# A change to a kernel

A Trainium2 kernel in raw Bass. Each change is traced through the code before it is run; then its result is given, and at the end why.

## The inputs

From the reference program:

~~~python
D_MODEL = 1024
BATCH = 1
SEQ = 256
DEPTH = 2
CHUNK = 64
N_META = 16
EPS = 1e-6
GLA_HEADS = 4
GLA_DV = D_MODEL // 2 // GLA_HEADS
GLA_DK = GLA_DV // 2
GLA_LOWRANK = 16
GLA_TAU = 16.0
FOX_DH = 64
FOX_HEADS = D_MODEL // 2 // FOX_DH
Q_BLOCK = 128
FORGET_BIAS_INIT = 4.0
D_FF = 128 * (-(-8 * D_MODEL // (3 * 128)))
CONV_W = 3
GLA_WIDTH = GLA_HEADS * GLA_DV
FOX_WIDTH = FOX_HEADS * FOX_DH
MIX_WIDTH = GLA_WIDTH + FOX_WIDTH
IN_SIZES = (GLA_HEADS * GLA_DK, GLA_HEADS * GLA_DK, GLA_WIDTH, GLA_WIDTH, GLA_LOWRANK,
            FOX_WIDTH, FOX_WIDTH, FOX_WIDTH, FOX_HEADS)
N_IN = sum(IN_SIZES)
DEPTH_2 = 1
ATTN_HEADS = 8
ATTN_KV_HEADS = 2
ATTN_HEAD_DIM = 64
Q_PER_KV = ATTN_HEADS // ATTN_KV_HEADS
WINDOW = 128
ATTN_BLOCK = WINDOW
ATTN_WIDTH = ATTN_HEADS * ATTN_HEAD_DIM
KV_WIDTH = ATTN_KV_HEADS * ATTN_HEAD_DIM
HGRN_HEADS = 4
HGRN_KEY_DIM = 128
HGRN_VAL_DIM = 128
HGRN_WIDTH = HGRN_HEADS * HGRN_VAL_DIM
HGRN_KEY_WIDTH = HGRN_HEADS * HGRN_KEY_DIM
def setup_inputs(seed=0):
    out = dict(first_inputs(seed))
    for name, value in second_inputs(seed + 1).items():
        if name != "x":
            out[name + "_2"] = value
    return out
def setup_inputs(seed=0):
    import zlib
    import numpy as np
    out = dict(_drawn_inputs(seed))
    spreads = {}
    factors = {'gla_norm': 2.797,
     'ln1_pre_2': 4.45,
     'ln1_post_2': 8.0,
     'ln2_post_2': 36.013,
     'attn_sinks_2': 21.648,
     'attn_out_norm_2': 5.398,
     'hgrn_lb_2': 8.0,
     'hgrn_out_norm_2': 8.0,
     'b_router_group_2': 3.673,
     'b_router_expert_2': 6.757}
    for name, (base, spread) in spreads.items():
        noise = np.random.default_rng([zlib.crc32(name.encode()), seed]).standard_normal(out[name].shape)
        drawn = base * np.exp(spread * noise) if base else spread * noise
        out[name] = __import__('jax').numpy.asarray(drawn.astype(out[name].dtype))
    for name, factor in factors.items():
        out[name] = (out[name] * factor).astype(out[name].dtype)
    return out
~~~

## The kernel

This version passes the check below. Parts that the changes do not touch are left out, as marked.

~~~python
from contextlib import ExitStack
import concourse.bass as bass
from concourse import mybir
F32 = mybir.dt.float32
F32R = mybir.dt.float32r
BF16 = mybir.dt.bfloat16
I32 = mybir.dt.int32
U32 = mybir.dt.uint32
ALU = mybir.AluOpType
ACT = mybir.ActivationFunctionType
AX_X = mybir.AxisListType.X
P = 128
DEPTH = 2
META = 16
T = 272
T2 = 256
D = 1024
KT = D // P
EPS = 1e-6
DFF = 2816
# ... lines 21 to 26 stand in the diff
HG_C = 32
NEXP = 32
OVER = 3
NBLK = NEXP + OVER
# ... lines 31 to 33 left out
SCORE_AT = [0, META, 2 * META + P]
HG_BANK = [5, 7]
HEADS = [0, 4, 1, 5, 2, 6, 3, 7]
CW = 256
# ... lines 38 to 41 left out
IN_AT = {"gq": 0, "gk": 256, "gv": 512, "gr": 1024, "glr": 1536, "fq": 1552, "fk": 2064, "fv": 2576, "ff": 3088}
IN_ORDER = [("fk", 0), ("fq", 0), ("fv", 0), ("fk", 1), ("fq", 1), ("fv", 1),
            ("gk", 0), ("gv", 0), ("gv", 1), ("gr", 0), ("gr", 1), ("gq", 0)]
# ... lines 45 to 47 left out
UP_FROM = [0] * (DEPTH - 1) + [META - 2]
DOWN_FROM = [0] * (DEPTH - 1) + [META]
# ... lines 50 to 52 left out
    at = 0
# ... lines 54 to 62 left out
def gemm_groups():
    out = []
    for l in range(DEPTH):
        out += [("in", l, i) for i in range(len(IN_ORDER))]
# ... lines 67 to 73 left out
def bank_pairs():
    pair, prev, last = {}, {}, {}
# ... lines 76 to 78 left out
        pair[kind, l, i], prev[kind, l, i] = b, last.get(b)
        last[b] = (kind, l, i)
# ... lines 81 to 100 left out
        self.sem, self.order, self.known = sem, order, known
# ... lines 102 to 104 left out
    def event(self, *key):
        self.order.append(self.flat(key))
        return 1
    def after(self, *key):
        return 1 if self.known is None else self.known[self.flat(key)] + 1
def build(nc, A, out, spread, known):
    orders = {}
    with ExitStack() as ctx:
        def sem(name):
            return ctx.enter_context(nc.semaphore(name))
        def signal(name):
            orders[name] = []
            numbers = None if known is None else {k: n for n, k in enumerate(known[name])}
            return Signal(sem("s_" + name), orders[name], numbers)
        top = [-(-nc.sbuf_base // 64) * 64]
        def sb(name, shape, dt=F32, at=None):
            n = 2 if dt == BF16 else 4
            for s in shape[1:]:
                n *= s
            if at is None:
                off, top[0] = top[0], top[0] + -(-n // 32) * 32
            else:
                off, at[0] = at[0], at[0] + -(-n // 32) * 32
                assert at[0] <= at[1], name
            return nc.alloc_sbuf_tensor_at(name, list(shape), dt, offset=off)
# ... lines 130 to 150 left out
        ident, ones_1 = sb("ident", [P, P]), sb("ones_1", [P, P])
        ones_d, ones_v, ones_a, ones_f = (sb(n, [P, P]) for n in ("ones_d", "ones_v", "ones_a", "ones_f"))
        after = sb("after", [P, P])
# ... lines 154 to 159 left out
        sel = sb("sel", [72, FOX_H], F32R)
# ... lines 161 to 183 left out
        late_end = top[0]
        glr1 = sb("glr1", [17, T])
        negc = sb("negc", [72, T], F32R)
# ... lines 187 to 196 stand in the diff
        Pq = sb("Pq", [P, 2, 3, T], at=m)
        m = [pq_at + 4 * 6 * T, late_end]
        part_sum = sb("part_sum", [P, 2, T], at=m)
# ... lines 200 to 209 left out
        m = [ada_at, ada_at + 2 * 8 * CW * 4]
# ... lines 211 to 252 left out
        ps = [ctx.enter_context(nc.psum_tensor(f"ps{i}", [P, 512], F32)) for i in range(8)]
        SUM = ps[7][:, 64:64 + T]
# ... lines 255 to 273 left out
        s_logged = signal("logged")
# ... lines 275 to 295 left out
        s_turned = signal("turned")
        s_pv = signal("pv")
# ... lines 298 to 314 left out
        s_gla_e = signal("gla_e")
# ... lines 316 to 330 left out
        s_drained_act = signal("drained_act")
# ... lines 332 to 346 left out
        s_rec2 = signal("rec2")
        s_routed = signal("routed")
        s_r = signal("r")
# ... lines 350 to 356 stand in the diff
        s_prob = signal("prob")
        s_ke = signal("ke")
        s_ke_copied = signal("ke_copied")
        s_va = signal("va")
        s_a_copied = signal("a_copied")
        s_pt2 = signal("pt2")
        s_prob2 = signal("prob2")
        s_drained_dve = signal("drained_dve")
# ... lines 365 to 398 left out
        def pair(g):
            return PAIR[g]
        ACT_DRAINS = {"gv", "gr", "fv", "fq", "fh", "qh", "gh", "ka", "qa", "ih"}
        def drained(eng, g):
            kind, l, i = g
            if kind in ("out", "down"):
                eng.wait_ge(s_xt.sem, s_xt.after("o" if kind == "out" else "d", l, 2 * i + 1))
            elif kind == "up":
                eng.wait_ge(s_convolved.sem, s_convolved.after(l, i))
            elif kind == "out2":
                eng.wait_ge(s_mixout.sem, s_mixout.after(2 * i + 1))
            else:
                name = (IN_ORDER if kind == "in" else IN2_ORDER)[i][0]
                if name in ACT_DRAINS or name == "gq":
                    eng.wait_ge(s_drained_act.sem, s_drained_act.after(g))
                if name not in ACT_DRAINS:
                    eng.wait_ge(s_drained_dve.sem, s_drained_dve.after(g))
# ... lines 416 to 434 left out
        def pieces(n):
# ... lines 436 to 458 left out
            if kind == "out2":
                cs = slice(CW * i, CW * (i + 1))
# ... lines 461 to 546 left out
        def stat_average(pe, key, i):
# ... lines 548 to 553 left out
            elif i == first and no:
# ... lines 555 to 557 left out
                else:
                    pe.wait_ge(s_logged.sem, s_logged.after(STATS[other][0]))
# ... lines 560 to 567 left out
        def stat_root(act, key):
# ... lines 569 to 574 left out
            act.activation(r, sum_bank(key)[:, 0:w], ACT.Ln, bias=epst[:, 0:1]).then_inc(s_logged.sem, s_logged.event(key))
            act.wait_ge(s_logged.sem, s_logged.after(key))
# ... lines 577 to 611 left out
        def gemm(pe, g, xkey, w, tokens=False, c0=0, order=range(8), between=None):
            if PREV[g]:
                drained(pe, PREV[g])
            b = pair(g)
            js = range(3 if g[0] == "down" else 1)
            k = 0
            for j in js:
                n = CHUNK_NO[(g, j)]
                pe.wait_ge(s_w_lo.sem, s_w_lo.after(CHUNKS[n]))
                h, lo = whi[SLOT[n]], wlo[SLOT[n]]
                nk = k_tiles(n)
                k0 = DOWN_K[j][0] if g[0] == "down" else 0
                fresh = xkey is not None and g[2] == 0
                if g[0] == "down" and g[2] == 0:
                    pe.wait_ge(s_h_lo.sem, s_h_lo.after(g[1], k0 + nk - 1))
                xa, xb = (hhi, hlo) if g[0] == "down" else (xhi, xlo)
                if tokens:
                    tiles = [(ps[b + 1][:, 0:CW], 0), (ps[b][:, 0:CW], META), (ps[b][:, CW:2 * CW], META + P)] \
                        if w == T else [(ps[b][:, 0:CW], 0), (ps[b][:, CW:2 * CW], P)]
                    for no_, (dst, t0) in enumerate(tiles):
                        for k in range(8):
                            if fresh and no_ == 0:
                                pe.wait_ge(s_x_lo.sem, s_x_lo.after(xkey, k))
                            a = slice(t0, t0 + P)
                            mm = product(pe, dst, xa[:, k, a], xb[:, k, a], h[:, k, :], lo[:, k, :], k == 0, k == 7)
                            n_ = len(tiles)
                            if between is not None and (8 * no_ + k) % n_ == n_ - 1:
                                between((8 * no_ + k) // n_)
                else:
                    for at, k in enumerate(order[:nk]):
                        if fresh:
                            pe.wait_ge(s_x_lo.sem, s_x_lo.after(xkey, k))
                        for mt in range(2):
                            c = slice(mt * P, mt * P + P)
                            mm = product(pe, ps[b + mt][:, c0:w], h[:, k, c], lo[:, k, c], xa[:, k0 + k, c0:w],
                                         xb[:, k0 + k, c0:w], at == 0 and j == js[0], at == nk - 1 and j == js[-1])
                        if between is not None:
                            between(k)
                mm.then_inc(s_w_used.sem, s_w_used.event(CHUNKS[n]))
# ... lines 651 to 714 left out
        def _(pool):
# ... lines 716 to 728 left out
            pool.memset(ones_d[:, :], 1.0 / D).then_inc(s_consts.sem, s_consts.event("ident"))
# ... lines 730 to 808 left out
        def _(act):
            def drain(g, dst, src, func=ACT.Copy, last=True, **k):
                i = act.activation(dst, src, func, **k)
                if last:
                    i.then_inc(s_drained_act.sem, s_drained_act.event(g))
            for dst, src in row_dmas[1::2]:
                act.dma_start(dst, src).then_inc(s_prm, 16)
            for l in range(DEPTH):
# ... lines 817 to 834 left out
                def probabilities(s):
                    act.wait_ge(s_nmax.sem, s_nmax.after(l, s, 2))
                    if s >= 2:
                        act.wait_ge(s_turned.sem, s_turned.after(l, s - 2))
                    for q, (q0, qn) in enumerate(TOK):
                        c = s * 3 + q
                        act.activation(Pq[0:qn, s % 2, q, 0:q0 + qn], ps[4][0:qn, SCORE_AT[q]:SCORE_AT[q] + q0 + qn], ACT.Exp, bias=nmx[0:qn, c:c + 1], accum_out=psm[0:qn, c:c + 1]).then_inc(s_pexp.sem, s_pexp.event(l, s, q))
                def turned_copy(h):
# ... lines 843 to 849 stand in the diff
                def mix_hi(k):
                    act.wait_ge(s_mixed.sem, s_mixed.after(l, k))
                    x_hi(act, ("mix", l), k, XN[:, k, :], T)
                for i, (name, h) in enumerate(IN_ORDER):
                    g = ("in", l, i)
                    s = i - 2
                    b = pair(g)
                    full, mt = la[:, 1:3, :].rearrange("p t n -> p (t n)"), la[0:META, 0, :]
# ... lines 858 to 867 stand in the diff
                    elif name == "gr":
                        for t in range(2):
                            drain(g, grT[:, 2 + t, :], ps[b + t][:, 0:T], ACT.Silu, last=(t == 1))
                        act.wait_ge(s_drained_act.sem, s_drained_act.after(("in", l, 9)))
# ... lines 872 to 874 left out
                    elif name == "fq":
                        for t in range(2):
                            drain(g, fqT[:, 2 * h + t, :], ps[b + t][:, 0:T], ACT.Copy, last=(t == 1), scale=0.125)
# ... lines 878 to 881 left out
                    if i == 0:
# ... lines 883 to 889 left out
                        act.activation(negc[64:72, :], fc, ACT.Copy).then_inc(s_fl_steps.sem, s_fl_steps.event("hi", l))
                    if i == 1:
                        act.wait_ge(s_z.sem, s_z.after(l))
                        act.activation(full, ps[6][:, :], ACT.Abs)
                        act.activation(mt, ps[7][0:META, 64:320], ACT.Abs).then_inc(s_z_steps.sem, s_z_steps.event("za", l))
# ... lines 895 to 900 left out
                    if i == 2:
                        act.wait_ge(s_gla_d.sem, s_gla_d.after(l))
                        act.activation(kd[:, 1:3, :].rearrange("p t n -> p (t n)"), ps[6][:, :], ACT.Exp, scale=1 / 16.0)
                        act.activation(kd[0:META, 0, :], ps[7][0:META, 64:320], ACT.Exp, scale=1 / 16.0)
                        act.activation(dec[:, :], ps[7][:, 340:348], ACT.Exp, scale=1 / 16.0).then_inc(s_gla_e.sem, s_gla_e.event(l))
                    if 0 <= s < FOX_H:
# ... lines 907 to 912 stand in the diff
                        turned_copy(s)
                product_done(act, ("in", l, 11))
                mix_hi(4)
                drain(("in", l, 11), gqT[:, 1, :], ps[pair(("in", l, 11)) + 1][:, 0:T], ACT.Copy, scale=0.125)
# ... lines 917 to 941 left out
                for i in range(FT + 2):
                    if i >= FT:
                        split_hi(act, CHUNK_NO[(("up", l, FT - 1), 0)] + 2 + i - FT)
                    if i < FT:
# ... lines 946 to 950 left out
                        for t in range(2):
                            f = i + FT * t
                            o = act.activation(cv[:, i % 2, t, c0:T], ps[pair(g) + t][:, c0:T], ACT.Identity,
# ... lines 954 to 960 left out
                    if i >= 2:
                        act.wait_ge(s_hidden.sem, s_hidden.after(l, i - 2))
                        act.activation(hhi[:, i - 2, c0:T], hf[:, i % 2, c0:T], ACT.Copy).then_inc(s_h_hi.sem, s_h_hi.event(l, i - 2))
# ... lines 964 to 978 left out
            act.activation(RS(("n3",)), RS(("n3",)), ACT.Ln, bias=epst[:, 0:1]).then_inc(s_logged.sem, s_logged.event(("n3",)))
            act.wait_ge(s_logged.sem, s_logged.after(("n3",)))
# ... lines 981 to 995 left out
            def turned_copy2(s):
# ... lines 997 to 999 left out
                act.activation(PT2[:, s % 2, :], ps[4][:, 0:384], ACT.Copy).then_inc(s_pt2.sem, s_pt2.event(s))
# ... lines 1001 to 1007 left out
            def hgrn_root(p):
                act.wait_ge(s_averaged.sem, s_averaged.after(("h", p), 0))
                act.activation(two(bb, p), ps[2 + p][:, :], ACT.Ln, bias=epst[:, 0:1]).then_inc(s_logged.sem, s_logged.event(("h", p)))
                act.wait_ge(s_logged.sem, s_logged.after(("h", p)))
# ... lines 1012 to 1016 left out
            for i, (name, h) in enumerate(IN2_ORDER):
# ... lines 1018 to 1026 left out
                if name == "ka":
                    drain(g, kaT[:, :], ps[b][:, 0:T2], last=False)
                    drain(g, vaT[:, :], ps[b + 1][:, 0:T2])
                elif name == "qa":
                    for t in range(2):
                        drain(g, qaT[:, 2 * h + t, :], ps[b + t][:, 0:T2], ACT.Copy, last=(t == 1), scale=0.125)
                elif name == "ih":
                    drain(g, ih[:, :, CW * h:CW * h + CW], ps[b][:, :].rearrange("p (t n) -> p t n", t=2))
                elif name == "gh":
                    for t in range(2):
                        drain(g, gh[:, 2 * h + t, :], ps[b + t][:, 0:T2], ACT.Copy if h == 0 else ACT.Silu, last=(t == 1))
                else:
                    dst, func = (fh, ACT.Sigmoid) if name == "fh" else (qh, ACT.Silu)
                    if h == 0:
                        for t in range(2):
                            drain(g, dst[:, t, :], ps[b + t][:, 0:T2], last=(t == 1))
                    else:
                        act.wait_ge(s_drained_act.sem, s_drained_act.after(("in2", 0, 2 if name == "fh" else 7)))
                        act.activation(two(dst, 0), two(dst, 0), func)
                        for t in range(2):
                            drain(g, dst[:, 2 + t, :], ps[b + t][:, 0:T2], func, last=(t == 1))
# ... lines 1048 to 1065 left out
                if i == 9:
# ... lines 1067 to 1070 left out
                    act.wait_ge(s_drained_act.sem, s_drained_act.after(g))
                    act.activation(two(gh, 0), two(gh, 0), ACT.Silu).then_inc(s_drained_act.sem, s_drained_act.event("gate"))
# ... lines 1073 to 1092 left out
            for h in range(2):
                for t in range(2):
                    act.wait_ge(s_htk.sem, s_htk.after(h, t))
                    act.activation(htk_hi[:, t, 512 * h:512 * h + 512], ps[2 * t + h][:, :], ACT.Copy).then_inc(s_htk_hi.sem, s_htk_hi.event(h, t))
            split_hi(act, EXPERTS_AT + 2)
            for k in range(KT):
                act.wait_ge(s_sorted.sem, s_sorted.after(k, 0))
                act.activation(Xs_hi[:, k, 0:SLOTS], ps[2 * (k % 4)][:, :], ACT.Copy).then_inc(s_xs_hi.sem, s_xs_hi.event(k))
# ... lines 1101 to 1104 left out
            def take_hi(b):
# ... lines 1106 to 1114 left out
                act.activation(xs_hi[:, b % 2, :, :], Xs_hi[:, :, bass.ds(at, P)].bitcast(F32), ACT.Copy).then_inc(s_slot_hi.sem, s_slot_hi.event(b))
            take_hi(0)
            take_hi(1)
            for b in range(NBLK + 1):
                if b >= 1:
# ... lines 1120 to 1122 left out
                    act.activation(hut_hi[:, (b - 1) % 2, :, :].rearrange("p j n -> p (j n)"), ps[2 + (b - 1) % 2][:, 0:256], ACT.Copy).then_inc(s_hut_hi.sem, s_hut_hi.event(b - 1))
# ... lines 1124 to 1134 left out
                if b >= 1:
# ... lines 1136 to 1138 left out
                    act.activation(Yb[:, (b - 1) % 2, 0:512], ps[4 + 2 * ((b - 1) % 2)][:, :], ACT.Copy).then_inc(s_y_left.sem, s_y_left.event(b - 1))
            act.preload_act_table_set("natural_log_exp_and_others")
            for t in range(2):
                act.wait_ge(s_yl[t], 32)
                act.wait_ge(s_tail_dve.sem, s_tail_dve.after("gates"))
                act.activation(yl[:, t, 0, :], yl[:, t, 0, :], ACT.Copy, scale=rt[:, t, 107:108]).then_inc(s_tail_act.sem, s_tail_act.event("tail_a", t))
# ... lines 1145 to 1151 left out
        def _(dve):
# ... lines 1153 to 1158 left out
            for l in range(DEPTH):
# ... lines 1160 to 1171 left out
                split_lo(dve, CHUNK_NO[(("in", l, 0), 0)] + 1)
                def maxima(s):
                    dve.wait_ge(s_scores.sem, s_scores.after(l, s))
                    for q, (q0, qn) in enumerate(TOK):
                        c = s * 3 + q
                        dve.tensor_reduce(nmx[0:qn, c:c + 1], ps[4][0:qn, SCORE_AT[q]:SCORE_AT[q] + q0 + qn], AX_X,
                                          ALU.max, negate=True).then_inc(s_nmax.sem, s_nmax.event(l, s, q))
                def meta_copy(h):
# ... lines 1180 to 1186 stand in the diff
                        dve.wait_ge(s_pexp.sem, s_pexp.after(l, s, q))
                        dve.reciprocal(pri[0:qn, c:c + 1], psm[0:qn, c:c + 1]).then_inc(s_recip.sem, s_recip.event(l, s, q))
                    for q, (q0, qn) in enumerate(TOK):
                        c = s * 3 + q
                        dve.wait_ge(s_recip.sem, s_recip.after(l, s, q))
                        v = Pq[0:qn, s % 2, q, 0:q0 + qn]
                        dve.tensor_scalar(v, v, pri[0:qn, c:c + 1], None, ALU.mult).then_inc(s_prob.sem, s_prob.event(l, s, q))
                def fox_out(j):
                    dve.wait_ge(s_pv.sem, s_pv.after(l, 2 * j + 1))
# ... lines 1196 to 1214 left out
                for i, (name, h) in enumerate(IN_ORDER):
                    g = ("in", l, i)
                    s = i - 2
                    b = pair(g)
                    if i == 10:
                        for c in range(2):
                            state(c)
                    if 0 <= s < FOX_H:
                        maxima(s)
# ... lines 1224 to 1231 stand in the diff
                        for t in range(2):
# ... lines 1233 to 1238 stand in the diff
                                dve.tensor_copy(sel[r0:r0 + 8, :], ident[r0:r0 + 8, r0:r0 + 8])
                        dve.wait_ge(s_small_glr.sem, s_small_glr.after(l))
                        dve.tensor_copy(glr1[0:16, :], ps[6][0:16, 0:T]).then_inc(s_glr.sem, s_glr.event(l))
# ... lines 1242 to 1249 left out
                    if i == 1:
                        split_lo(dve, CHUNK_NO[(g, 0)] + 2)
                        dve.wait_ge(s_z_steps.sem, s_z_steps.after("zc", l))
                        full, mt = la[:, 1:3, :].rearrange("p t n -> p (t n)"), la[0:META, 0, :]
                        dve.scalar_tensor_tensor(full, ps[6][:, :], 0.0, full, ALU.min, ALU.subtract)
                        dve.scalar_tensor_tensor(mt, ps[7][0:META, 64:320], 0.0, mt, ALU.min, ALU.subtract).then_inc(s_la.sem, s_la.event(l))
# ... lines 1256 to 1272 stand in the diff
                        fox_norm((i - 5) // 2)
                    ada_pieces(dve, l, "in", i)
                    if i == 10:
                        for c in range(2, 5):
                            state(c)
# ... lines 1278 to 1291 left out
                def residual(kind, tag, i, last_chunk):
# ... lines 1293 to 1299 left out
                    for t in range(2):
                        c0 = DOWN_FROM[l] if kind == "down" else 0
                        o = dve.tensor_tensor(XT[:, 2 * i + t, c0:T], ps[pair(g) + t][:, c0:T], XT[:, 2 * i + t, c0:T], ALU.add)
# ... lines 1303 to 1316 left out
                for i in range(FT + 2):
                    if i >= FT:
                        split_lo(dve, CHUNK_NO[(("up", l, FT - 1), 0)] + 2 + i - FT)
                    if i < FT:
# ... lines 1321 to 1324 left out
                        for t in range(2):
                            dve.scalar_tensor_tensor(cv[:, s, t, c0 + 1:T], ps[pair(g) + t][:, c0:T - 1], col("conv_w", (l * 3 + 1) * 2 * FT + i + FT * t), cv[:, s, t, c0 + 1:T], ALU.mult, ALU.add).then_inc(s_tap1.sem, s_tap1.event(l, i, t))
# ... lines 1327 to 1362 left out
            for k in range(KT):
                dve.scalar_tensor_tensor(XT[:, k, META:T], XT[:, k, META:T], col("final_norm", k), RS(("nf",)), ALU.mult, ALU.mult).then_inc(s_xt.sem, s_xt.event(("f",), k))
            dve.wait_ge(s_xt.sem, s_xt.after(("f",), KT - 1))
            def modulated(key, n_, sh):
                dve.wait_ge(s_gsc.sem, s_gsc.after())
                dve.wait_ge(s_rooted.sem, s_rooted.after(key))
                for i in range(KT + 2):
                    if i < KT:
                        dve.scalar_tensor_tensor(XN[:, i, 0:T2], XT[:, i, META:T], gsc[:, n_, i:i + 1], RS(key), ALU.mult, ALU.mult).then_inc(s_scaled_n.sem, s_scaled_n.event(key, i))
# ... lines 1372 to 1433 left out
            def hgrn_gate(h):
                dve.wait_ge(s_scaled2.sem, s_scaled2.after(h))
                if h < 2:
                    dve.wait_ge(s_drained_act.sem, s_drained_act.after("gate"))
                else:
                    dve.wait_ge(s_drained_act.sem, s_drained_act.after(("in2", 0, 10)))
# ... lines 1440 to 1442 left out
            for i, (name, h) in enumerate(IN2_ORDER):
# ... lines 1444 to 1458 left out
                if i == 3:
                    dve.wait_ge(s_drained_act.sem, s_drained_act.after(g))
# ... lines 1461 to 1470 left out
                if i == 8:
                    dve.wait_ge(s_drained_act.sem, s_drained_act.after(g))
# ... lines 1473 to 1530 left out
            def post_norm(key, n_, tag):
                dve.wait_ge(s_rooted.sem, s_rooted.after(key))
                for i in range(KT + 1):
# ... lines 1534 to 1539 left out
                    dve.tensor_tensor(XT[:, k, META:T], XT[:, k, META:T], XN[:, k, 0:T2], ALU.add).then_inc(s_xt.sem, s_xt.event((tag,), k))
# ... lines 1541 to 1546 left out
            for k in range(KT):
                dve.scalar_tensor_tensor(XN[:, k, 0:T2], XT[:, k, META:T], gsc[:, 2, k:k + 1], RS(("n5",)), ALU.mult, ALU.mult).then_inc(s_scaled_n.sem, s_scaled_n.event(("n5",), k))
# ... lines 1549 to 1559 left out
            def row_of(n, src, cs):
                r(dve.tensor_copy(inv[:, cs], src))
                r(dve.tensor_scalar(skip[:, cs], inv[:, cs], 0.0, 1.0e6, ALU.is_equal, ALU.mult))
                dve.scalar_tensor_tensor(dest[:, cs], inv[:, cs], -1.0, skip[:, cs], ALU.add, ALU.add).then_inc(s_dest.sem, s_dest.event(n))
# ... lines 1564 to 1626 left out
            for h in range(2):
                for t in range(2):
                    dve.wait_ge(s_htk_hi.sem, s_htk_hi.after(h, t))
                    cs = slice(512 * h, 512 * h + 512)
                    dve.tensor_tensor(htk_lo[:, t, cs], ps[2 * t + h][:, :], htk_hi[:, t, cs].bitcast(F32), ALU.subtract).then_inc(s_htk_lo.sem, s_htk_lo.event(h, t))
# ... lines 1632 to 1711 left out
            for t in range(2):
                dve.wait_ge(s_tail_act.sem, s_tail_act.after("tail_rt", t))
                for h in range(2):
                    if t == 0:
                        dve.wait_ge(s_gain.sem, s_gain.after(h))
                    cs = slice(512 * h, 512 * h + 512)
                    dve.scalar_tensor_tensor(yl[:, t, 1, cs], yl[:, t, 1, cs], ss[:, t:t + 1], ps[6 + h][:, :], ALU.mult, ALU.mult).then_inc(s_tail_dve.sem, s_tail_dve.event("tail_n", t, h))
                for h in range(2):
                    dve.wait_ge(s_tail_dve.sem, s_tail_dve.after("tail_n", t, h))
                    dve.wait_ge(s_resid.sem, s_resid.after(t, h))
                    cs = slice(512 * h, 512 * h + 512)
                    dve.tensor_tensor(yl[:, t, 1, cs], ps[2 * t + h][:, :], yl[:, t, 1, cs], ALU.add).then_inc(s_tail_dve.sem, s_tail_dve.event("done", t, h))
        @block.tensor
        def _(pe):
            pe.wait_ge(s_consts.sem, s_consts.after("ident"))
            pe.wait_ge(s_x, 48)
            for k in range(KT):
                if k >= 4:
                    pe.wait_ge(s_xt.sem, s_xt.after(("x0",), k - 4))
                for t, (a, w) in enumerate(TOK):
                    o = pe.transpose(ps[1 + k % 4][:, a:a + w], xs[0:w, t, k * P:k * P + P], ident[0:w, 0:w])
# ... lines 1733 to 1737 left out
            for b in range(RBLK):
                k = min(P, NROWS - b * P)
                o = pe.transpose(ps[0][:, b * P:b * P + k], prm[0:k, b, :], ident[0:k, 0:k])
            o.then_inc(s_prm_turned.sem, s_prm_turned.event())
            pe.wait_ge(s_consts.sem, s_consts.after("first"))
            for l in range(DEPTH):
                key = ("n1", l)
                def scores(s, qs):
                    h, p, hb = s, s // 2, 64 * (s % 2)
# ... lines 1747 to 1750 left out
                    if s % 4 == 0:
                        drained(pe, ("in", l, 3 * (s // 4)))
                        drained(pe, ("in", l, 3 * (s // 4) + 1))
                    for q in qs:
                        q0, qn = TOK[q]
                        end, a = q0 + qn, SCORE_AT[q]
                        pe.matmul(ps[4][0:qn, a:a + end], fqT[hb:hb + 64, p, q0:end], fkT[hb:hb + 64, p, 0:end], start=True, stop=False)
# ... lines 1758 to 1761 left out
                def turn_head(h):
                    if h == 0:
                        pe.wait_ge(s_gla_e.sem, s_gla_e.after(l))
                        if l == 0:
                            pe.wait_ge(s_bc44.sem, s_bc44.after())
                    else:
                        pe.wait_ge(s_pt_copied.sem, s_pt_copied.after(l, h - 1))
# ... lines 1769 to 1784 stand in the diff
                        pe.wait_ge(s_fox_o.sem, s_fox_o.after(l, j - 1))
                    if h % 4 == 0:
# ... lines 1787 to 1799 stand in the diff
                    bank, at, part = GLA_U[c]
                    for p in range(2):
                        for hh in range(2):
                            c0 = at + p * P
                            o = pe.matmul(ps[bank][64 * hh:64 * hh + 64, c0:c0 + P], kd[rows, t, p * P + 64 * hh:p * P + 64 * hh + 64],
                                          gvt[rows, t, (2 * p + hh) * P:(2 * p + hh + 1) * P], start=True, stop=True)
                    if c in (1, 3, 4):
                        o.then_inc(s_gla_u.sem, s_gla_u.event(l, part))
                def gla_out(h, c):
                    p, hb = h // 2, 64 * (h % 2)
                    t, r0_, rn = GLA_CHUNKS[c]
                    pe.wait_ge(s_state.sem, s_state.after(l, c, p))
                    q0 = TOK[t][0] + r0_
                    o = pe.matmul(ps[GLA_BANK[h]][:, q0:q0 + rn], ST[hb:hb + 64, p, c, :], gqT[hb:hb + 64, p, q0:q0 + rn],
# ... lines 1814 to 1826 stand in the diff
                    if 4 <= i < 4 + FOX_H and k == 1:
                        values_rest(i - 4)
                    if 3 <= i < 3 + FOX_H and k == 3:
                        turn_head(i - 3)
                    if 3 <= i < 3 + FOX_H and k == 4:
                        turn_meta(i - 3)
                    if 2 <= i < 2 + FOX_H and k == 5:
                        scores(i - 2, (0, 1))
# ... lines 1835 to 1841 stand in the diff
                        gla_increment(1)
                    if i == 11 and k == 2:
                        pe.wait_ge(s_pt_copied.sem, s_pt_copied.after(l, FOX_H - 1))
                        gla_increment(2)
                        gla_increment(4)
                    if i == 11 and k == 3:
                        for p in range(2):
# ... lines 1849 to 1858 stand in the diff
                            pe.wait_ge(s_small, SMALL_ALL)
                        pe.wait_ge(s_logged.sem, s_logged.after(key))
                        for k in range(KT):
# ... lines 1862 to 1865 left out
                    if i == 1:
                        pe.wait_ge(s_glr.sem, s_glr.after(l))
                        pe.wait_ge(s_fz.sem, s_fz.after(l))
                        A_, B_, M_ = slice(META, META + P), slice(META + P, T), slice(0, META)
                        pe.matmul(ps[6][:, 0:256], glr1[:, A_], wa1[:, l, :], start=True, stop=True)
                        pe.matmul(ps[6][:, 256:512], glr1[:, B_], wa1[:, l, :], start=True, stop=True)
                        pe.matmul(ps[7][0:META, 64:320], glr1[:, M_], wa1[:, l, :], start=True, stop=True).then_inc(s_z.sem, s_z.event(l))
                    if i == 2:
# ... lines 1874 to 1876 left out
                        pe.matmul(ps[7][0:META, 64:320], after[0:META, 0:META], la[0:META, 0, :], start=True, stop=True)
# ... lines 1878 to 1882 left out
                drained(pe, ("in", l, 10))
                pe.wait_ge(s_drained_dve.sem, s_drained_dve.after(("in", l, 11)))
# ... lines 1885 to 1887 left out
                def gla_average(k):
                    if k == 4:
                        pe.wait_ge(s_drained_act.sem, s_drained_act.after(("in", l, 11)))
# ... lines 1891 to 1900 left out
                for i in range(4):
                    if i == 0:
                        gemm(pe, ("out", l, i), ("mix", l), T, order=(4, 5, 6, 7, 0, 1, 2, 3), between=gla_average)
                    else:
                        gemm(pe, ("out", l, i), ("mix", l), T)
# ... lines 1906 to 1908 left out
                pe.wait_ge(s_logged.sem, s_logged.after(("n2", l)))
# ... lines 1910 to 1919 left out
                pe.wait_ge(s_logged.sem, s_logged.after(key))
                mod_columns(pe, 3 * l + 2)
            def scores2(s):
                h = HEADS[s]
                j, g_ = h % 4, h // 4
                hb = 64 * g_
                if s:
                    pe.wait_ge(s_pt2.sem, s_pt2.after(s - 1))
                if s in (0, 4):
                    drained(pe, ("in2", 0, 1 + s))
# ... lines 1930 to 1986 left out
            def within2(k):
                if i == 2 and k == 2:
                    drained(pe, ("in2", 0, 0))
# ... lines 1990 to 1997 left out
                if i == 7 and k == 4:
                    drained(pe, ("in2", 0, 4))
                    drained(pe, ("in2", 0, 6))
# ... lines 2001 to 2009 left out
                if i == 10 and k in (4, 5):
                    drained(pe, ("in2", 0, 9))
# ... lines 2012 to 2039 left out
            pe.wait_ge(s_logged.sem, s_logged.after(("h", 1)))
# ... lines 2041 to 2052 left out
            pe.wait_ge(s_logged.sem, s_logged.after(("n5",)))
            for i in range(4):
                drained(pe, ("out2", 0, i))
# ... lines 2056 to 2081 left out
            pe.matmul(ps[6][:, P + NEXP:P + 2 * NEXP], nbS[:, :], ident[0:NEXP, 0:NEXP], start=True, stop=True).then_inc(s_moe_sums.sem, s_moe_sums.event("ranked"))
# ... lines 2083 to 2119 left out
            def narrow(b):
# ... lines 2121 to 2129 left out
                for j in range(2):
                    for h in range(2):
                        d = ps[4 + 2 * (b % 2) + h][:, :]
                        cs = slice(512 * h, 512 * h + 512)
# ... lines 2134 to 2191 left out
~~~

## The check

Each version is built for the chip and then run in the instruction-level simulator with its race detector on. The run must end, and the outputs must be finite and agree with the reference within bounds. A version can fail by a data race, a semaphore race, a deadlock, NaN or inf, wrong values, a read of memory that it has not written, or a refusal by the build. The simulator fills memory that was never written with NaN and refuses most reads of bytes that still belong to an earlier tile.

## Change 1, to the kernel above

~~~diff
--- before.py
+++ after.py
@@ -21,6 +21,8 @@
 FT = DFF // P
 FOX_H = 8
 TOK = [(0, META), (META, P), (META + P, P)]
+TAIL = T - 2 * P
+PT_AT = (0, T, T + P + 32)
 GLA_CHUNKS = [(0, 0, META), (1, 0, 64), (1, 64, 64), (2, 0, 64), (2, 64, 64)]
 ATT_H = 8
 HG_H = 4
@@ -187,10 +189,11 @@
         nmx, psm, pri = sb("nmx", [P, 24]), sb("psm", [P, 24]), sb("pri", [P, 24])
         assert top[0] <= nc.sbuf_usable_end
         m = [mix_at, mix_end]
-        gkt, gvt, fvt = sb("gkt", [P, 3, 256], at=m), sb("gvt", [P, 3, 512], at=m), sb("fvt", [P, 3, 512], at=m)
+        gvt, fvt = sb("gvt", [P, 3, 512], at=m), sb("fvt", [P, 3, 512], at=m)
+        ft = nc.alloc_sbuf_tensor_at("ft", [P, 2, T], F32, offset=m[0])
         gqT, grT = sb("gqT", [P, 2, T], at=m), sb("grT", [P, 4, T], at=m)
         fqT, fkT = sb("fqT", [P, 4, T], at=m), sb("fkT", [P, 4, T], at=m)
-        PTs, PTm = sb("PTs", [P, 2, 384], at=m), sb("PTm", [META, 2, T], at=m)
+        PTs, PTm = sb("PTs", [P, 2, PT_AT[2]], at=m), sb("PTm", [TAIL, 2, 32], at=m)
         la, kd, ST = sb("la", [P, 3, 256], at=m), sb("kd", [P, 3, 256], at=m), sb("ST", [P, 2, 5, P], at=m)
         dec = sb("dec", [P, 8], at=m)
         m = [pq_at, pq_at + 4 * 6 * T]
@@ -350,7 +353,6 @@
         s_r_exp = signal("r_exp")
         s_glr = signal("glr")
         s_la = signal("la")
-        s_kd = signal("kd")
         s_negc = signal("negc")
         s_pt_copied = signal("pt_copied")
         s_ptm_copied = signal("ptm_copied")
@@ -843,7 +845,7 @@
                     act.wait_ge(s_turned.sem, s_turned.after(l, h))
                     if h >= 2:
                         act.wait_ge(s_pv.sem, s_pv.after(l, h - 2))
-                    act.activation(PTs[:, h % 2, :], ps[5][:, 0:384], ACT.Copy).then_inc(s_pt_copied.sem, s_pt_copied.event(l, h))
+                    act.activation(PTs[:, h % 2, :], ps[5][:, 0:PT_AT[2]], ACT.Copy).then_inc(s_pt_copied.sem, s_pt_copied.event(l, h))
                 def fox_square(j):
                     act.wait_ge(s_fox_o.sem, s_fox_o.after(l, j))
                     stat_square(act, ("f", l, j), 0, XN[:, 4 + j, :])
@@ -858,10 +860,9 @@
                     if name in ACT_DRAINS:
                         product_done(act, g)
                     if name in ("gv", "fv"):
-                        t = gvt if name == "gv" else fvt
-                        cs = slice(CW * h, CW * h + CW)
-                        drain(g, t[:, 1:3, cs], ps[b][:, :].rearrange("p (t n) -> p t n", t=2), last=False)
-                        drain(g, t[0:META, 0, cs], ps[b + 1][0:META, 0:CW])
+                        for t in range(2):
+                            o = act.activation(ft[:, t, :], ps[b + t][:, 0:T], ACT.Copy)
+                        o.then_inc(s_drained_act.sem, s_drained_act.event("features", g))
                     elif name == "gr" and h == 0:
                         for t in range(2):
                             drain(g, grT[:, t, :], ps[b + t][:, 0:T], ACT.Copy, last=(t == 1))
@@ -907,6 +908,12 @@
                         probabilities(s)
                     if i < 11:
                         split_hi(act, CHUNK_NO[(g, 0)] + 2)
+                    if name in ("gv", "fv"):
+                        act.wait_ge(s_turned.sem, s_turned.after("features", g))
+                        t, big, small = (gvt, 1, 0) if name == "gv" else (fvt, 0, 2)
+                        cs = slice(CW * h, CW * h + CW)
+                        drain(g, t[:, big:big + 2, cs], ps[b][:, :].rearrange("p (t n) -> p t n", t=2), last=False)
+                        drain(g, t[0:META, small, cs], ps[b + 1][0:META, 0:CW])
                     if i in (4, 6, 8, 10):
                         fox_square((i - 4) // 2)
                     if 0 <= s < FOX_H:
@@ -1180,7 +1187,7 @@
                     dve.wait_ge(s_turned.sem, s_turned.after(l, h))
                     if h >= 2:
                         dve.wait_ge(s_pv.sem, s_pv.after(l, h - 2))
-                    dve.tensor_copy(PTm[:, h % 2, :], SUM[0:META, :]).then_inc(s_ptm_copied.sem, s_ptm_copied.event(l, h))
+                    dve.tensor_copy(PTm[:, h % 2, :], ps[5][0:TAIL, PT_AT[2]:PT_AT[2] + 32]).then_inc(s_ptm_copied.sem, s_ptm_copied.event(l, h))
                 def normalise(s):
                     for q, (q0, qn) in enumerate(TOK):
                         c = s * 3 + q
@@ -1224,8 +1231,10 @@
                     if name not in ACT_DRAINS:
                         product_done(dve, g)
                     if name == "gk":
-                        dve.tensor_copy(gkt[:, 1:3, :], ps[b][:, :].rearrange("p (t n) -> p t n", t=2))
-                        dve.tensor_copy(gkt[0:META, 0, :], ps[b + 1][0:META, 0:CW]).then_inc(s_drained_dve.sem, s_drained_dve.event(g))
+                        dve.wait_ge(s_turned.sem, s_turned.after("features", ("in", l, 5)))
+                        for t in range(2):
+                            o = dve.tensor_copy(ft[:, t, :], ps[b + t][:, 0:T])
+                        o.then_inc(s_drained_dve.sem, s_drained_dve.event("features", g))
                     elif name == "gq":
                         dve.tensor_scalar(gqT[:, 0, :], ps[b][:, 0:T], 0.125, None, ALU.mult).then_inc(s_drained_dve.sem, s_drained_dve.event(g))
                     elif name == "fk":
@@ -1233,6 +1242,9 @@
                             o = dve.tensor_copy(fkT[:, 2 * h + t, :], ps[b + t][:, 0:T])
                         o.then_inc(s_drained_dve.sem, s_drained_dve.event(g))
                     if i == 0:
+                        for s_ in range(2):
+                            dve.memset(Pq[0:META, s_, 0, META:P], 0.0)
+                            dve.memset(Pq[96:P, s_, 1, META + P:2 * P], 0.0)
                         if l == 0:
                             dve.wait_ge(s_consts.sem, s_consts.after("first"))
                             for r0 in (0, 64):
@@ -1256,17 +1268,17 @@
                         if l == 0:
                             dve.wait_ge(s_bc.sem, s_bc.after())
                             dve.tensor_copy(bc44[:, :], ps[5][:, 0:44]).then_inc(s_bc44.sem, s_bc44.event())
-                    if i == 6:
-                        dve.wait_ge(s_gla_e.sem, s_gla_e.after(l))
-                        dve.wait_ge(s_drained_dve.sem, s_drained_dve.after(g))
-                        dve.tensor_tensor(kd[:, 1:3, :], kd[:, 1:3, :], gkt[:, 1:3, :], ALU.mult)
-                        dve.tensor_tensor(kd[0:META, 0, :], kd[0:META, 0, :], gkt[0:META, 0, :], ALU.mult).then_inc(s_kd.sem, s_kd.event(l))
                     if 0 <= s < FOX_H:
                         normalise(s)
                     if i in (4, 6, 8, 10):
                         fox_out((i - 4) // 2)
                     if i < 11:
                         split_lo(dve, CHUNK_NO[(g, 0)] + 2)
+                    if name == "gk":
+                        dve.wait_ge(s_gla_e.sem, s_gla_e.after(l))
+                        dve.wait_ge(s_turned.sem, s_turned.after("features", g))
+                        dve.tensor_tensor(kd[:, 1:3, :], kd[:, 1:3, :], ps[b][:, :].rearrange("p (t n) -> p t n", t=2), ALU.mult)
+                        dve.tensor_tensor(kd[0:META, 0, :], kd[0:META, 0, :], ps[b + 1][0:META, 0:CW], ALU.mult).then_inc(s_drained_dve.sem, s_drained_dve.event(g))
                     if 0 <= s < FOX_H:
                         meta_copy(s)
                     if i in (5, 7, 9):
@@ -1769,16 +1781,14 @@
                         pe.wait_ge(s_ptm_copied.sem, s_ptm_copied.after(l, h - 1))
                     pe.wait_ge(s_prob.sem, s_prob.after(l, h, 2))
                     pr = Pq[:, h % 2, :, :]
-                    pe.transpose(ps[5][:, 0:P], pr[:, 1, META:META + P], ident[:, :])
-                    pe.transpose(ps[5][:, P:2 * P], pr[:, 2, META:META + P], ident[:, :])
-                    pe.transpose(ps[5][:, 2 * P:3 * P], pr[:, 2, META + P:T], ident[:, :])
+                    pe.transpose(ps[5][:, 0:META], pr[0:META, 0, 0:P], ident[0:META, 0:META])
+                    pe.transpose(ps[5][:, META:META + P], pr[:, 1, 0:P], ident[:, :])
+                    pe.transpose(ps[5][:, META + P:T], pr[:, 2, 0:P], ident[:, :])
                 def turn_meta(h):
                     pr = Pq[:, h % 2, :, :]
-                    if h in (3, 5, 7):
-                        pe.wait_ge(s_logged.sem, s_logged.after(("f", l, (h - 3) // 2)))
-                    pe.transpose(SUM[0:META, 0:META], pr[0:META, 0, 0:META], ident[0:META, 0:META])
-                    pe.transpose(SUM[0:META, META:META + P], pr[:, 1, 0:META], ident[:, :])
-                    pe.transpose(SUM[0:META, META + P:T], pr[:, 2, 0:META], ident[:, :]).then_inc(s_turned.sem, s_turned.event(l, h))
+                    pe.transpose(ps[5][:, PT_AT[1]:PT_AT[1] + 32], pr[96:P, 1, P:2 * P], ident[96:P, 96:P])
+                    pe.transpose(ps[5][:, PT_AT[1] + 32:PT_AT[2]], pr[:, 2, P:2 * P], ident[:, :])
+                    pe.transpose(ps[5][0:TAIL, PT_AT[2]:PT_AT[2] + 32], pr[96:P, 2, 2 * P:T], ident[96:P, 96:P]).then_inc(s_turned.sem, s_turned.event(l, h))
                 def values(h):
                     j, hb = h // 2, 64 * (h % 2)
                     if h % 2 == 0 and j:
@@ -1787,13 +1797,13 @@
                         drained(pe, ("in", l, 2 + 3 * (h // 4)))
                     pe.wait_ge(s_pt_copied.sem, s_pt_copied.after(l, h))
                     pe.wait_ge(s_ptm_copied.sem, s_ptm_copied.after(l, h))
-                    pe.matmul(ps[6][hb:hb + 64, 0:T], fvt[0:META, 0, 64 * h:64 * h + 64], PTm[:, h % 2, :], start=True, stop=False)
+                    pe.matmul(ps[6][hb:hb + 64, 0:T], fvt[:, 0, 64 * h:64 * h + 64], PTs[:, h % 2, 0:T], start=True, stop=False)
                 def values_rest(h):
                     hb = 64 * (h % 2)
                     d = ps[6][hb:hb + 64, :]
                     cs = slice(64 * h, 64 * h + 64)
-                    pe.matmul(d[:, META:T], fvt[:, 1, cs], PTs[:, h % 2, 0:2 * P], start=False, stop=False)
-                    pe.matmul(d[:, META + P:T], fvt[:, 2, cs], PTs[:, h % 2, 2 * P:3 * P], start=False, stop=True).then_inc(s_pv.sem, s_pv.event(l, h))
+                    pe.matmul(d[:, P:T], fvt[:, 1, cs], PTs[:, h % 2, PT_AT[1] + 16:PT_AT[2]], start=False, stop=False)
+                    pe.matmul(d[:, 2 * P:T], fvt[0:TAIL, 2, cs], PTm[:, h % 2, 16:32], start=False, stop=True).then_inc(s_pv.sem, s_pv.event(l, h))
                 def gla_increment(c):
                     t, r0_, rn = GLA_CHUNKS[c]
                     rows = slice(r0_, r0_ + rn)
@@ -1814,13 +1824,27 @@
                                   start=True, stop=True)
                     if c == 4:
                         o.then_inc(s_gla_o.sem, s_gla_o.event(l, h))
+                def turn_features(g):
+                    b, name = pair(g), IN_ORDER[g[2]][0]
+                    if name == "gk":
+                        pe.wait_ge(s_drained_dve.sem, s_drained_dve.after("features", g))
+                    else:
+                        pe.wait_ge(s_drained_act.sem, s_drained_act.after("features", g))
+                    big, small = (0, 2 * P) if name == "fv" else (META, 0)
+                    for t in range(2):
+                        for u in range(2):
+                            c = big + P * u
+                            pe.transpose(ps[b][:, CW * u + P * t:CW * u + P * t + P], ft[:, t, c:c + P], ident[:, :])
+                        o = pe.transpose(ps[b + 1][0:META, P * t:P * t + P], ft[:, t, small:small + META], ident[:, :])
+                    o.then_inc(s_turned.sem, s_turned.event("features", g))
                 def within(k):
+                    if k == 2 and i and IN_ORDER[i - 1][0] in ("gk", "gv", "fv"):
+                        turn_features(("in", l, i - 1))
                     if k == 0 and i in (6, 8, 10):
-                        pe.wait_ge(s_ptm_copied.sem, s_ptm_copied.after(l, i - 4))
                         stat_average(pe, ("f", l, (i - 6) // 2), 0)
                     if i == 9 and k < 4:
                         if k == 0:
-                            pe.wait_ge(s_ptm_copied.sem, s_ptm_copied.after(l, 5))
+                            pe.wait_ge(s_logged.sem, s_logged.after(("f", l, 1)))
                         mod_columns(pe, 3 * l, (2 * k, 2 * k + 1))
                     if 4 <= i < 4 + FOX_H and k == 0:
                         values(i - 4)
@@ -1835,7 +1859,7 @@
                     if 2 <= i < 2 + FOX_H and k == 6:
                         scores(i - 2, (2,))
                     if i == 10 and k == 5:
-                        pe.wait_ge(s_kd.sem, s_kd.after(l))
+                        drained(pe, ("in", l, 6))
                         drained(pe, ("in", l, 8))
                         pe.wait_ge(s_pexp.sem, s_pexp.after(l, FOX_H - 1, 2))
                         gla_increment(0)
@@ -1849,10 +1873,9 @@
                             pe.wait_ge(s_state.sem, s_state.after(l, 1, p))
                         gla_increment(3)
                     if i == 11 and k == 6:
-                        pe.wait_ge(s_ptm_copied.sem, s_ptm_copied.after(l, FOX_H - 1))
                         stat_average(pe, ("f", l, 3), 0)
                 for i, (name, h) in enumerate(IN_ORDER):
-                    gemm(pe, ("in", l, i), key, T, tokens=name in ("gk", "gv", "fv"), between=within)
+                    gemm(pe, ("in", l, i), key, T, between=within)
                     s = i - 2
                     if i == 0:
                         if l == 0:
~~~

### Trace

1. Hunks in order.
 - Constants: TAIL=16, PT_AT=(0,272,432).
 - SBUF: `gkt` goes; `ft` [P,2,272] is placed at the offset that `gqT` takes next; PTs becomes 432 wide; PTm becomes [16,2,32].
 - `s_kd` is removed.
 - ACT `turned_copy` reads ps[5] 0:432. gv/fv are copied to `ft`, then drained after a PE turn.
 - DVE `meta_copy` reads ps[5][0:16,432:464]. gk goes to `ft`. Two Pq memsets are added. The kd product reads ps[b].
 - PE: new `turn_head`, `turn_meta`, `values`, `values_rest`, `turn_features`. Waits in `within` change. `tokens` is dropped from the in-gemm.

2. Sizes. PTs is 2*432*4 = 3456 bytes against 3072; PTm is 256 against 2176; gkt returns 3072. The region shrinks. `ft` is 2176 bytes, exactly gqT's bytes, and m does not advance for it. ps[5] is used up to column 464 of 512.

3. Attention geometry. Keys are now tiled 0:128, 128:256, 256:272.
 - `turn_head` columns 0:272 hold keys 0..127 for all 272 queries.
 - `turn_meta` columns 272:304 come from `pr[96:P, 1, P:2 * P]`, queries 112..143. Columns 304:432 are queries 144..271.
 - `d[:, P:T]` has 144 columns, and PTs 288:432 has 144, starting at query 128.
 - PTm 16:32 is queries 256..271, matching `d[:, 2 * P:T]`.
 Earlier queries have no key in those tiles under a causal rule. The mask itself is in left-out lines, but the score extents end at q0+qn as before.

4. Are all Pq bytes written? Block 0 reads columns 0:128: Exp writes 0:16, the memset 16:128. Block 1, rows 96..127, reads 128:256: Exp writes 128:144, the memset 144:256. Block 2 is written over 0:272. Starts 0 and 96 name legal quadrants. DVE writes the zeros at i=0; PE waits `s_prob`, incremented by later DVE work on a strict FIFO queue. The zeros are rewritten every layer. Other owners of pq_at are in left-out lines; the memset sits after `product_done(dve, g)` of gemm 0, since fk is DVE-drained.

5. Feature layout. For fv, big=0 and small=256: `ps[b][:, CW * u + P * t...]` holds token block u, feature half t, so the drain with (t n) puts blocks into fvt[:,0:2] and the last 16 tokens into fvt[0:16,2]. For gv/gk, big=16 and small=0 give slots 1, 2 and 0. Every drained column of ps[b+1][0:16,0:256] is written. `values` with K=128 reads fully written fvt[:,0] and PTs; `values_rest` reads only rows 0:16 of fvt slot 2. The first product has start=True over 0:272, so the later parts accumulate.

6. Can `ft` be overwritten early? Uses are i=2, 5, 6, 7, 8. ACT at 5 has already waited turned("features") of 2. DVE at 6 waits for that of 5. ACT at 7 has no such wait for gk's turn, but `product_done(act, g)` waits for gemm 7, and gk's turn is issued inside gemm 7 at k=2, ahead of its last matmuls. The Trainium skill states that matmuls start and complete in program order. ACT at 8 waited for 7. gqT is written only after gemm 11. The alias holds.

7. Deadlock? Trip i=2: ACT copies features, PE turns them in gemm 3 at k=2, ACT drains, and gemm 4 needs drained(2). Trip i=6: DVE normalises head 4 and runs fox_out(1), needing pv(3), from gemm 7 k=1; then it waits for the turn at k=2, whose feature event was set earlier in trip 6. turn_head(4) at k=3 needs prob(4), already issued. meta_copy(4) needs gemm 7 k=4. Trip i=8: the turn is in gemm 9 k=2, and before it `s_logged` ("f",l,1) needs gemm 8's average and ACT trip 7. No cycle appears, provided pair(i) differs from pair(i+1); `bank_pairs` is partly left out, and the earlier overlap of drains with gemms fits two alternating pairs.

8. Semaphores. All `s_turned` increments come from PE in program order, drained_act from ACT, drained_dve from DVE. Keys ("features", g) and g are distinct. gk is outside ACT_DRAINS, so `drained(pe, ("in", l, 6))` waits for the kd product, which replaces s_kd.

9. Bank 7 after the removed ptm waits. SUM no longer carries PTm. turn_head(0) waits gla_e before any average of f. mod_columns at gemm 9 waits f1's logged in place of the chain that went through turn_meta(5). Successive averages have the `STATS[other]` wait, in partly left-out code.

10. Bank 5 gained a DVE reader. Does PE overwrite it early? turn_head(h) waits pt_copied(h-1) and ptm_copied(h-1). At i=11 k=2 only pt_copied(7) is named, but values(7) at k=0 of the same gemm waited ptm_copied(7). Writes against reads are ordered.

11. Do ACT and DVE meet in bank 5? Both copies wait only on s_turned(l,h); ACT reads columns 0:432, DVE 432:464, partitions 0..15 shared. Nothing orders them. The bytes are disjoint and both accesses are reads, so no value depends on the order. The Trainium skill says that on silicon two engines reading one bank and quadrant at once raise a collision, reads included. Whether the detector counts a read pair is not shown, so this stays open.

12. Row tiles. In bank 5 a K=16 transpose at row 0 and K=32 ones at row 96 are separated by full-height transposes, which use every row group. The skill's row-tile collision needs two small tiles running together; the full-height ones lie between. kd's product takes one PSUM and one SBUF input, which is legal.

13. Geometry, zeros, `ft` reuse and waits all close. The riskiest new access is the DVE read of bank 5 beside ACT's; overwrite of it is closed by `pe.wait_ge(s_ptm_copied.sem, s_ptm_copied.after(l, h))`. The remaining doubt is the read pair of step 11. The forecast leans to a pass, with a bank conflict as the rival.

Verdict before the run: it passes the check (chance of passing: 62 in 100).

### Result

The version failed with a data race.

~~~text
PsumBankConflict: PSUM bank conflict (core 0): PE WRITE(ps5) and the earlier PE WRITE(ps5) both use PSUM bank 5, partitions 0-31, and nothing orders them: the earlier instruction is PE instruction #239 and engine PE is only synchronized with PE instructions through #208. PSUM collision: two Tensor Engine matmuls from different row tiles (stationary operands at SBUF partitions 0 and 96, tiling mode 32x128) write the same PSUM bank quadrant (partitions 0-127 and 0-127) without ordering. The PE array runs different row tiles of one tiling mode concurrently; on trn2 this is NRT error 1004 (PSUM_COLLISION) at 4 or more fp32 columns per matmul and silently wrong sums at 1-2 columns.
Prior Instruction I-7539 :  PE Matmult wait:S[s_prob]>=3 out=[dt.float32@ps5_set:[[512, 128], [1, 16]]] in=[dt.float32@ident_71_set:[[128, 16], [1, 16]], dt.float32@Pq_124_set:[[1632, 16], [1, 128]]] start_tensor_calc=True stop_tensor_calc=True is_transpose=True tile_size=(32, 128) tile_position=(0, 0) 
Current Instruction I-7548 :  PE Matmult out=[dt.float32@ps5_set+272:[[512, 128], [1, 32]]] in=[dt.float32@ident_71_set+12384:[[128, 32], [1, 32]], dt.float32@Pq_124_set+157072:[[1632, 32], [1, 128]]] start_tensor_calc=True stop_tensor_calc=True is_transpose=True tile_size=(32, 128) tile_position=(96, 0) 
~~~

## Trying a fix

The message names two PE writes to bank 5, partitions 0-31: instruction #239, the first transpose of `turn_head` (stationary `pr[0:META, 0, 0:P]`, row tile 0), and the current one, `pr[96:P, 1, P:2 * P]` in `turn_meta`, row tile 96, at column 272. PE has synchronized only through #208. The change brought both in; step 12 relied on full-height transposes between them, which give no semaphore ordering. The third `turn_meta` transpose has the same row tile. One wait on the first transpose's own increment, before `turn_meta`, orders both; across heads `s_pt_copied` already does. Full-height inputs would instead need more zeroed rows. Step 11's pair is also unordered: ACT and DVE read bank 5 on shared partitions 0-15. Making `meta_copy` wait on `s_pt_copied`, itself after `s_turned`, mends it.

~~~diff
--- before.py
+++ after.py
@@ -1185,5 +1185,5 @@
                                           ALU.max, negate=True).then_inc(s_nmax.sem, s_nmax.event(l, s, q))
                 def meta_copy(h):
-                    dve.wait_ge(s_turned.sem, s_turned.after(l, h))
+                    dve.wait_ge(s_pt_copied.sem, s_pt_copied.after(l, h))
                     if h >= 2:
                         dve.wait_ge(s_pv.sem, s_pv.after(l, h - 2))
@@ -1782,8 +1782,9 @@
                     pe.wait_ge(s_prob.sem, s_prob.after(l, h, 2))
                     pr = Pq[:, h % 2, :, :]
-                    pe.transpose(ps[5][:, 0:META], pr[0:META, 0, 0:P], ident[0:META, 0:META])
+                    pe.transpose(ps[5][:, 0:META], pr[0:META, 0, 0:P], ident[0:META, 0:META]).then_inc(s_turned.sem, s_turned.event("head", l, h))
                     pe.transpose(ps[5][:, META:META + P], pr[:, 1, 0:P], ident[:, :])
                     pe.transpose(ps[5][:, META + P:T], pr[:, 2, 0:P], ident[:, :])
                 def turn_meta(h):
+                    pe.wait_ge(s_turned.sem, s_turned.after("head", l, h))
                     pr = Pq[:, h % 2, :, :]
                     pe.transpose(ps[5][:, PT_AT[1]:PT_AT[1] + 32], pr[96:P, 1, P:2 * P], ident[96:P, 96:P])
~~~

PE waits for the row-0 transpose to complete before either row-96 write, so both reported row tiles are ordered. The extra event is issued by PE in program order and the later counts follow from the recorded order. The DVE copy now follows ACT's; ACT needs only `fox_out` of the same trip, which precedes `meta_copy`, so no cycle shows in printed lines. Bank 7 after the removed waits rests on left-out lines and could hide a second fault. Chance of passing: 72 in 100.

The patched version passed the check.

The run confirms that the patched version passes; it was not run on a chip. The patch cures the row-tile fault with one ordering wait and keeps the new key tiling. The `meta_copy` hunk was not tested alone, so the runs do not show whether this check needs it. "ACT needs only `fox_out`" is false: it also needs `maxima` and `normalise` of that trip, which precede `meta_copy` too.

## Why change 1 failed

The Trainium skill's PSUM page gives the rule: different row tiles of one mode may not write one bank quadrant unordered, whatever the columns. In the original kernel `turn_head` put only full-height transposes into bank 5.

On a chip the harm is unclear (not run). Two full-height transposes and likely six gemm products lie between. Matmuls start and complete in order, which alone does not show that such a gap ends the overlap.

The trace in hindsight. Step 12 went wrong. It saw the pair, then closed it with "separated by full-height transposes, which use every row group". The PSUM page says that synchronization between row tiles is "up to software". The printed slices `pr[0:META, ...]` and `pr[96:P, ...]` with one destination bank showed the fault before the run.

Step 11 is also partly false: "no value depends on the order". Its "wait only on s_turned(l,h)" also leaves out the `s_pv` wait that both copies make for h >= 2, though that wait does not order them against each other. The page measures a ScalarE read with a VectorE read in one bank and quadrant as an error on every execute, with colliding reads mostly returning wrong data, disjoint columns included. So `turned_copy` beside `meta_copy` was a second hazard on a chip, though not run there and not the one reported. The patched version orders the two copies. Step 13 left this as the rival but named the wrong pair of engines, and its "waits all close" repeats the error of step 12.

To carry over. When a transpose or matmul is narrowed to a few input partitions, list the row tile of every PE write to that PSUM bank and quadrant. Two different row tiles of one mode there need explicit ordering; full-height matmuls between them did not satisfy this checker.
